# A change to a kernel

A Trainium2 kernel in raw Bass. Each change is traced through the code before it is run; then its result is given, and at the end why.

## The inputs

From the reference program:

~~~python
D_MODEL = 1024
BATCH = 1
SEQ = 256
DEPTH = 2
HEAD_DIM = 64
RET_HEADS = 4
RET_DK = 64
RET_DV = 128
DIL_HEADS = 4
SB_HEADS = 4
MIX_WIDTH = RET_HEADS * RET_DV + DIL_HEADS * HEAD_DIM + SB_HEADS * HEAD_DIM
IN_SIZES = (RET_HEADS * RET_DK, RET_HEADS * RET_DK, RET_HEADS * RET_DV, RET_HEADS * RET_DV,
            DIL_HEADS * HEAD_DIM, DIL_HEADS * HEAD_DIM, DIL_HEADS * HEAD_DIM,
            SB_HEADS * HEAD_DIM, SB_HEADS * HEAD_DIM, SB_HEADS * HEAD_DIM)
IN_WIDTH = sum(IN_SIZES)
D_FF = 2816
BLOCK = 128
RET_CHUNK = 128
WINDOWS = (128, 512, 2048)
DILATIONS = (1, 4, 16)
ROPE_THETA = 10000.0
ALPHA = (2.0 * DEPTH) ** 0.25
BETA = (8.0 * DEPTH) ** -0.25
LN_EPS = 1e-5
GN_EPS = 1e-6
FFN_RES = 0.5
N_MOD = 9
GRID_W = 64
CTX_LEN = 256
N_Q_HEADS = 8
N_KV_HEADS = 2
ATTN_WIDTH = N_Q_HEADS * HEAD_DIM
KV_WIDTH = N_KV_HEADS * HEAD_DIM
Q_BLOCK = 128
POOL_WINDOWS = (2, 4, 8, 16)
N_POOL_GROUPS = 4
POOL_GROUP_DIM = 128
CONV_WIDTH = D_MODEL
CONV_K = 3
def setup_inputs(seed=0):
    out = dict(first_inputs(seed))
    for name, value in second_inputs(seed + 1).items():
        if name != "x":
            out[name + "_2"] = value
    return out
def setup_inputs(seed=0):
    import zlib
    import numpy as np
    out = dict(_drawn_inputs(seed))
    spreads = {}
    factors = {'b_ada': 5.326,
     'ctx_2': 8.0,
     'c_ctx_2': 5.193,
     'b_mod_2': 8.0,
     'q_norm_g_2': 8.0,
     'k_norm_g_2': 8.0,
     'pool_scale_2': 8.0}
    for name, (base, spread) in spreads.items():
        noise = np.random.default_rng([zlib.crc32(name.encode()), seed]).standard_normal(out[name].shape)
        drawn = base * np.exp(spread * noise) if base else spread * noise
        out[name] = __import__('jax').numpy.asarray(drawn.astype(out[name].dtype))
    for name, factor in factors.items():
        out[name] = (out[name] * factor).astype(out[name].dtype)
    return out
~~~

## The kernel

This version passes the check below. Parts that the changes do not touch are left out, as marked.

~~~python
from contextlib import ExitStack
import numpy as np
import concourse.bass as bass
from concourse import mybir
F32 = mybir.dt.float32
R32 = mybir.dt.float32r
ALU = mybir.AluOpType
ACT = mybir.ActivationFunctionType
AX_X = mybir.AxisListType.X
P = 128
S = 256
TT = S // P
D = 1024
KC = D // P
# ... lines 15 to 59 left out
    def at(self, name, inst=0):
        return inst * len(self.names) + self.names.index(name) + 1
    def sig(self, name):
        assert self.names[self.next] == name, (self.names[self.next], name)
        self.next = (self.next + 1) % len(self.names)
        return self.s
def stack_constants():
# ... lines 67 to 70 left out
    out["ones"] = np.ones((P, P), np.float32)
    out["later"] = (i[:, None] > i[None, :]).astype(np.float32)
    out["strict"] = (i[:, None] < i[None, :]).astype(np.float32)
    lg = np.log1p(-np.exp2(-5.0 - np.arange(NH)))
# ... lines 75 to 110 left out
CONSTS = ("ident", "ones", "later", "strict", "decay", "windows", "closed", "rope1")
MIXER_ONLY = ("later", "strict", "decay", "windows", "closed", "rope1")
CONSTS2 = ("pool", "w_grp", "rope2", "qk_gain", "p_scale", "w_router", "conv_w", "slot_no")
def build(nc, A, out):
    with ExitStack() as ctx:
        def sb(name, shape):
            return ctx.enter_context(nc.sbuf_tensor(name, shape, F32))
        def sem(name):
            return ctx.enter_context(nc.semaphore(name))
        def steps(name, names):
            return Steps(sem(name), names)
# ... lines 122 to 161 left out
        rstd = sb("rstd", [P, 8])
# ... lines 163 to 165 left out
        K = {n: sb("k_" + n, list(A[n].shape)) for n in CONSTS if n not in MIXER_ONLY}
        k_mixer = sb("k_mixer", [P, 2048])
        at = 0
        for n in MIXER_ONLY:
            size = int(np.prod(A[n].shape[1:]))
            K[n] = k_mixer[:, at:at + size]
            at += size
        assert at == 2048
        K["decay"] = K["decay"].rearrange("p (h s) -> p h s", h=NH)
        K["rope1"] = K["rope1"].rearrange("p (n t k) -> p n t k", n=4, t=TT)
        psum = ctx.enter_context(nc.psum_tensor("psum", [P, 8, 512], F32))
# ... lines 177 to 258 left out
        mod_freed = [sem(f"mod_freed{s}") for s in range(2)]
        bias_landed = sem("mod_bias_landed")
        odd_bias = sem("odd_mixer_bias_landed")
        zeroed = sem("zeroed")
        cond_sig = sem("cond_sigmoid")
        pe_mod = sem("mod_acc_summed")
        cond_made = sem("conditions")
        cond_set = sem("cond_now_set")
        mod_taken = sem("mod_taken")
        mod_stored = sem("mod_stored")
        hi_gu = sem("gate_up_high")
        hi_d = sem("down_high")
        lo_gu = sem("gate_up_low")
        lo_d = sem("down_low")
        u_low = sem("uT_low")
        pe_gu = sem("pe_gate_up")
        act_silu = sem("act_silu")
        dve_h = sem("dve_hidden")
        pe_down = sem("pe_down")
        cols_landed = sem("shift_scale_landed")
        cols_ready = sem("scale_plus_one")
        rows_landed = sem("gate_landed")
        gain_landed = sem("ln_gain_landed")
        lnb_landed = sem("ln_bias_landed")
        lnb_late = sem("last_ln_bias_landed")
        x_gained = sem("x_times_gain")
        x_biased = sem("x_plus_bias")
        acc_t0 = sem("first_token_tile_summed")
        acc_half = sem("half_of_second_token_tile_summed")
        pn_var = sem("norm_variance")
        pn_sqrt = sem("norm_sqrt")
        tr_first = sem("uT_first_tile")
        pn_x = sem("x_tok_tiles")
        s_ctx = sem("ctx_loaded")
        ctx_cols = sem("ctx_shift_scale_landed")
        qm_clean = sem("qm_zeroed_again")
        tr_pe = sem("turned_banks")
# ... lines 296 to 306 stand in the diff
        m2_pe = steps("mix2_pe", "c0 c1 p00 p01 p10 p11 p02 p12 kT q pool0 pool1 S0 S1 grp0 grp1 T0 S2".split()
                      + sum([([f"T{n + 1}"] if n < 15 else []) + [f"V{n}"] + ([f"S{n + 3}"] if n < 13 else [])
                             for n in range(16)], [])
                      + ["yT0", "yT1", "out"])
        m2_act = steps("mix2_act", "c0 c1 p00 p01 p10 p11 rms p02 p12 kT q e0 e1 grp0 grp1 PT0".split()
                       + sum([([f"e{n + 1}"] if n < 15 else []) + [f"PT{n}"] for n in range(1, 16)], []) + ["yT0"])
        m2_dve = steps("mix2_dve", ["sq", "rope", "q", "pool0", "pool1"] + [f"max{n}" for n in range(16)]
                       + ["y", "yT1"])
        cv_pe = steps("conv_pe", sum([[f"f{fb}a", f"f{fb}"] for fb in range(KC)], []) + ["out"])
        cv_act = steps("conv_act", [f"f{fb}" for fb in range(KC)])
        cv_dve = steps("conv_dve", [f"f{fb}" for fb in range(KC)])
        conv_high = sem("conv_weights_high")
        conv_low = sem("conv_weights_low")
        r_pe = steps("router_pe", ["logits", "affT", "slotT"] + [f"g{k}" for k in range(KC)] + [f"s{k}" for k in range(KC)])
        r_act = steps("router_act", ["exp"] + [f"{a}{k}" for a in "gs" for k in (0, 2, 4, 6)])
        r_dve = steps("router_dve", ["max", "aff", "slot", "sel"] + [f"g{k}" for k in (1, 3, 5, 7)] + ["rest"]
                      + [f"s{k}" for k in (1, 3, 5, 7)])
        e_pe = steps("expert_pe", [f"k{k}" for k in range(KC)] + ["gT", "hT"] + [f"d{q}" for q in range(4)])
        e_out = sem("expert_output_added")
        e_set = sem("expert_tokens_and_gates_set")
        e_act = steps("expert_act", ["silu", "hT", "R"])
        e_dve = steps("expert_dve", ["h", "gT", "R"])
        FFN_TILES = 2 * LAYERS * TILES
        MIXIN_S, MIXOUT_S = (7, 0, 6, 1, 2), (3, 4, 5, 8)
        STEPS = 2 * PAIRS + 1
        LAYER_FILLS = [STEPS + 1] * 3 + [STEPS] * 3 + [3] + [2] * 5
        fills = [LAYERS * n for n in LAYER_FILLS]
        before = {}
        for phase, slots_, units in (("in", MIXIN_S, 1), ("out", MIXOUT_S, 1), ("moe0", range(SLOTS), 2 * EXPERTS),
                                     ("cin", range(SLOTS), 1), ("cout", range(4), 1),
                                     ("moe1", range(SLOTS), 2 * EXPERTS)):
            for s in slots_:
                before[phase, s] = fills[s]
                fills[s] += units - (2 if phase.startswith("moe") and KC - SPARE <= s < KC else 0)
        def ring_slot(b):
            return (b - SPARE) % KC
        def slot_landed(phase, s):
# ... lines 344 to 348 left out
        def _(sp):
# ... lines 350 to 394 left out
            def ffn_stream(l, k):
# ... lines 396 to 399 left out
                if k == 1:
                    for c in (2, 3):
                        mod_chunk(l * JOBS_LAYER + (FIRST_JOBS + 2 * PAIRS - 1), c, PAIRS - 1)
                    sp.wait_ge(m_pe.s, m_pe.at("out", l))
# ... lines 404 to 409 left out
            for l in range(LAYERS):
# ... lines 411 to 414 left out
                for u in range(MIX_USES):
# ... lines 416 to 422 left out
                    elif s >= 6:
                        last = u - 6 if u < MIX_IN_USES else s
                        sp.wait_ge(m_pe.s, m_pe.at(f"p{MIX_GROUPS[last // 2]}1", l))
# ... lines 426 to 435 left out
            sp.wait_ge(m_pe.s, m_pe.at("out", LAYERS - 1))
            for g in (2, 0, 1, 3, 4):
                s = MIXIN_S[g]
# ... lines 439 to 500 left out
            def m2_done(name):
                return m2_pe.s, m2_pe.at(name)
# ... lines 503 to 505 left out
            first_slots(0, [(s, m2_done("p12")) for s in MIXIN_S])
# ... lines 507 to 531 left out
        def _(pool):
# ... lines 533 to 570 left out
            for name in CONSTS:
                if name not in MIXER_ONLY:
                    pool.dma_start(K[name][:], A[name]).then_inc(s_const, 16)
# ... lines 574 to 576 left out
            for l in range(LAYERS):
                for k in range(3):
# ... lines 579 to 583 left out
                    if s == 0:
                        for name in MIXER_ONLY:
                            pool.dma_start(K[name], A[name]).then_inc(s_mixer_const, 16)
# ... lines 587 to 613 left out
        def _(pe):
            ident = K["ident"]
            def keep_running(bank, n):
                for _ in range(n):
                    pe.matmul(psum[:, bank, 0:256], ident[:, :], K["ones"][:, :].unsqueeze(1).to_broadcast([P, 2, P]),
                              start=True, stop=True, skip_group_check=True)
# ... lines 620 to 635 left out
            def mod_sum(job, bank=6, acc=mod_acc):
                pe.wait_ge(mod_freed[1], job * 2 + 2)
                pe.wait_ge(mod_taken, job)
                for q in range(4):
                    ins = pe.matmul(psum[32 * q:32 * q + 32, bank, 0:256], K["ones"][:, 0:32], acc[:, 256 * q:256 * q + 256],
# ... lines 641 to 651 left out
            def turn_tile(ready, t):
                pe.wait_ge(pn_x, ready)
                for kc in range(KC):
                    c = P * (kc % 4)
                    ins = pe.transpose(psum[:, 4 + 2 * t + kc // 4, c:c + P], x_tok[:, t, P * kc:P * kc + P], ident[:, :])
                    if kc % 4 == 3:
                        ins.then_inc(tr_pe, 1)
            def turn_tiles(first, waits=None):
                for t in range(TT):
                    if waits:
                        keep_running(0 if t else 7, waits[t])
                    turn_tile(first + t, t)
                if waits:
                    keep_running(0, waits[2])
# ... lines 666 to 668 left out
            def turned(inst):
                if inst in UT_TURNS:
                    pe.wait_ge(tr_first, 4 * UT_TURNS.index(inst) + 4)
                pe.wait_ge(tr_act, inst + 2)
# ... lines 673 to 711 left out
            def times_rows(src, at, t, blocks, order, halves=(0, 1)):
                for kc in blocks:
# ... lines 714 to 718 left out
            def mixer(l):
# ... lines 720 to 726 left out
                def project(g, t, bank, blocks=range(KC), turns=None):
                    for kc in blocks:
                        if turns is not None:
                            turned_first(turns, kc)
                        u = 2 * MIX_GROUPS.index(g) + kc // 4
                        s = slot(u) if kc % 4 == 0 else MIX_S[u]
                        ins = pe.matmul(psum[:, bank, :], uT[:, kc, P * t:P * t + P],
                                        part(W[:, s, :], 0, 4, 512)[:, kc % 4, :], start=(kc == 0), stop=(kc == KC - 1))
                    if blocks[-1] == KC - 1:
                        ins.then_inc(m_pe.sig(f"p{g}{t}"), 1)
                def row_sum(n):
                    mod_sum(l * JOBS_LAYER + (FIRST_JOBS + PAIRS + n), MIX_BANK[n], mix_acc[n])
                def heads_turned(g, bank):
# ... lines 740 to 744 left out
                    ins.then_inc(m_pe.sig(f"qk{g}"), 1)
                def scores(b):
# ... lines 747 to 755 left out
                            ins = pe.matmul(bk[:, S:3 * P], k_[:, P:S], q[:, P:S], start=True, stop=True)
                    ins.then_inc(m_pe.sig(f"A{b}"), 1)
                def second(b):
                    kind, hb = ATT[b]
                    bk = psum[:, 4 + 2 * (b % 2):6 + 2 * (b % 2), :]
                    if kind == DIL:
                        pe.wait_ge(m_dve.s, m_dve.at(f"p{b}", l))
                        for hh in range(2):
                            for c in range(3):
                                ins = pe.transpose(bk[:, hh, P * c:P * c + P], att[b % 2][:, hh, P * c:P * c + P], ident[:, :])
                    else:
                        pe.wait_ge(m_dve.s, m_dve.at(f"lk{b}", l))
                        for hh in range(2):
                            lk = stb_z[:, hh, :]
                            pe.matmul(bk[:, hh, 0:3 * P], K["later"][:, :], lk, start=True, stop=False, skip_group_check=True)
                            ins = pe.matmul(bk[:, hh, P:S], K["ones"][:, :], lk[:, S:3 * P], start=False, stop=True,
                                            skip_group_check=True)
                    ins.then_inc(m_pe.sig(f"B{b}"), 1)
                def values(b):
                    kind, hb = ATT[b]
                    if kind == DIL:
                        pe.wait_ge(m_act.s, m_act.at(f"PT{b}", l))
                    elif kind == STB:
                        pe.wait_ge(m_dve.s, m_dve.at(f"am{b}", l))
                    else:
                        pe.wait_ge(m_dve.s, m_dve.at(f"r{b}", l))
                    for hh in range(2):
                        h, w = 2 * hb + hh, VW[kind]
                        pT = dil_pT[:, hh, :] if kind == DIL else att[b % 2][:, hh, :]
                        v = proj[:, :, VCOL[kind] + w * h:VCOL[kind] + w * h + w]
                        if kind == RET:
                            o = [psum[:, 4 + t, w * h:w * h + w] for t in range(TT)]
                        else:
                            o = [psum[:, 1 + kind, S * t + w * h:S * t + w * h + w] for t in range(TT)]
                        pe.matmul(o[0], pT[:, 0:P], v[:, 0, :], start=True, stop=True)
                        pe.matmul(o[1], pT[:, P:S], v[:, 0, :], start=True, stop=False)
                        ins = pe.matmul(o[1], pT[:, S:3 * P], v[:, 1, :], start=False, stop=True)
                    ins.then_inc(m_pe.sig(f"C{b}"), 1)
# ... lines 794 to 813 stand in the diff
                pe.wait_ge(m_dve.s, m_dve.at("qk3", l))
                heads_turned(5, 7)
                scores(0)
                row_sum(2)
                project(0, 1, 1)
                pe.wait_ge(m_act.s, m_act.at("qk4", l))
                pe.wait_ge(m_dve.s, m_dve.at("qk5", l))
                scores(1)
                second(0)
                pe.wait_ge(m_act.s, m_act.at("ev00", l))
                project(1, 0, 0)
                values(0)
                scores(2)
                second(1)
                pe.wait_ge(m_act.s, m_act.at("ev01", l))
                project(1, 1, 1)
                pe.wait_ge(mod_taken, l * JOBS_LAYER + (FIRST_JOBS + 2 * PAIRS - 2))
                values(1)
                scores(3)
                second(2)
                pe.wait_ge(m_act.s, m_act.at("ev10", l))
                project(2, 0, 0)
                pe.wait_ge(m_dve.s, m_dve.at("y0", l))
                values(2)
                pe.wait_ge(m_dve.s, m_dve.at("rot0", l))
                heads_turned(0, 4)
                heads_turned(1, 5)
                pe.wait_ge(m_act.s, m_act.at("ev11", l))
                row_sum(3)
                second(3)
                pe.wait_ge(m_act.s, m_act.at("qk0", l))
                pe.wait_ge(m_dve.s, m_dve.at("qk1", l))
                scores(4)
                pe.wait_ge(m_dve.s, m_dve.at("y1", l))
                keep_running(3, 3)
                values(3)
                scores(5)
                pe.wait_ge(m_act.s, m_act.at("ev20", l))
                project(2, 1, 0)
# ... lines 853 to 862 left out
                y_turned(4)
                y_turned(6)
                values(4)
                values(5)
                order = (4, 5, 6, 7, 0, 1, 2, 3)
                at = {u: slot(MIX_IN_USES + u) for u in range(4)}
                pe.wait_ge(mod_taken, l * JOBS_LAYER + (FIRST_JOBS + 2 * PAIRS - 1))
                pe.wait_ge(tr_act, l * 4 + 4)
                times_rows(y_now, at, 0, (4, 5, 6, 7), order)
                times_rows(y_now, at, 1, (4, 5), order)
                pe.wait_ge(m_dve.s, m_dve.at("y", l))
                y_turned(0)
                y_turned(2)
                times_rows(y_now, at, 1, (6, 7), order)
                pe.wait_ge(tr_dve, l * 4 + 4)
                times_rows(y_now, at, 0, (0, 1, 2, 3), order).then_inc(acc_t0, 1)
                row_sum(4)
                times_rows(y_now, at, 1, (0, 1, 2, 3), order, (0,)).then_inc(acc_half, 1)
                times_rows(y_now, at, 1, (0, 1, 2, 3), order, (1,)).then_inc(m_pe.sig("out"), 1)
            for job in range(FIRST_JOBS):
                for c in range(4):
                    if 4 * job + c == 6:
                        pe.wait_ge(s_const, 16 * (len(CONSTS) - len(MIXER_ONLY)))
                        turn_tiles(1)
                        keep_running(3, 9)
                    if 4 * job + c == 7:
                        keep_running(3, 2)
                    mod_quarter(job, job, c, bank=job, first=job)
            for job in range(FIRST_JOBS):
                pe.wait_ge(mod_taken, job + 1)
                for h in range(2):
                    ins = pe.matmul(psum[:, 2, 8 * job + h:8 * job + 8:2], first_row[job][:, P * h:P * h + P], ident[:, 0:97:32],
                                    start=True, stop=True)
            ins.then_inc(pe_cols, 1)
            keep_running(3, 12)
            for l in range(LAYERS):
                if l:
# ... lines 900 to 923 stand in the diff
                    pe.wait_ge(m2_act.s, m2_act.at(f"c{b}"))
                for n, g in enumerate(((0, 1), (2,), (3, 4))[b]):
                    s = in_slot("in", MIXIN_S[g]) if t == 0 else MIXIN_S[g]
                    for kc in range(KC):
                        ins = pe.matmul(psum[:, 3 * t + b, 256 * n:256 * n + 256], uT[:, kc, P * t:P * t + P],
                                        part(W[:, s, :], 0, KC, 256)[:, kc, :], start=(kc == 0), stop=(kc == KC - 1))
                ins.then_inc(m2_pe.sig(f"p{t}{b}"), 1)
            pe.wait_ge(m2_act.s, m2_act.at("p12"))
            pe.wait_ge(m2_dve.s, m2_dve.at("rope"))
            for n, src in enumerate((ctx_kv[:, 0, 0:P], ctx_kv[:, 1, 0:P], proj2[:, 0, 512:640], proj2[:, 1, 512:640])):
                ins = pe.transpose(psum[:, 4, P * n:P * n + P], src, ident[:, :])
            ins.then_inc(m2_pe.sig("kT"), 1)
            for j in range(4):
                for t in range(TT):
                    c = S * (j % 2) + P * t
                    ins = pe.transpose(psum[:, 5 + j // 2, c:c + P], proj2[:, t, P * j:P * j + P], ident[:, :])
            ins.then_inc(m2_pe.sig("q"), 1)
            pe.wait_ge(s_const2, 16 * len(CONSTS2))
            for i in range(2):
                for g in (2 * i, 2 * i + 1):
                    for t in range(TT):
                        ins = pe.matmul(psum[:, 2 + i, S * (g % 2):S * (g % 2) + S], proj2[:, t, 768 + P * g:768 + P * g + P],
                                        pool_c[:, g, t, :], start=(t == 0), stop=(t == TT - 1))
                ins.then_inc(m2_pe.sig(f"pool{i}"), 1)
            pe.wait_ge(m2_act.s, m2_act.at("q"))
            pe.wait_ge(m2_dve.s, m2_dve.at("q"))
            def qk2(n):
                h, t = n // 2, n % 2
                pe.matmul(psum[:, 4 + n % 2, :], qm[:, 2 * (h % 4) + h // 4, P * t:P * t + P], kT2[:, :],
                          start=True, stop=True).then_inc(m2_pe.sig(f"S{n}"), 1)
            def prob_turned(n):
                pe.wait_ge(m2_act.s, m2_act.at(f"e{n}"))
                for c in range(4):
                    ins = pe.transpose(psum[:, 6 + n % 2, P * c:P * c + P], prob[:, n % 2, P * c:P * c + P], ident[:, :])
                ins.then_inc(m2_pe.sig(f"T{n}"), 1)
            qk2(0)
            qk2(1)
            for i in range(2):
                pe.wait_ge(m2_dve.s, m2_dve.at(f"pool{i}"))
                for g in (2 * i, 2 * i + 1):
                    ins = pe.matmul(psum[:, 2 + i, S * (g % 2):S * (g % 2) + S], w_grp[:, g, :], pooledT[:, g, :],
                                    start=True, stop=True)
                ins.then_inc(m2_pe.sig(f"grp{i}"), 1)
            prob_turned(0)
            qk2(2)
            for n in range(16):
                h, t = n // 2, n % 2
                if n < 15:
                    prob_turned(n + 1)
                pe.wait_ge(m2_act.s, m2_act.at(f"PT{n}"))
                kv = 128 + HD * (h // 4)
                for c, v in enumerate((ctx_kv[:, 0, kv:kv + HD], ctx_kv[:, 1, kv:kv + HD],
                                       proj2[:, 0, 512 + kv:512 + kv + HD], proj2[:, 1, 512 + kv:512 + kv + HD])):
                    ins = pe.matmul(psum[:, t, HD * h:HD * h + HD], probT[:, n % 2, P * c:P * c + P], v,
                                    start=(c == 0), stop=(c == 3))
                ins.then_inc(m2_pe.sig(f"V{n}"), 1)
                if n < 13:
                    qk2(n + 3)
            order = (4, 5, 6, 7, 0, 1, 2, 3)
            at = {u: in_slot("out", MIXOUT_S[u]) for u in (2, 3)}
            times_rows(lambda kc: uT[:, kc, :], at, 1, (4, 5, 6, 7), order)
            pe.wait_ge(m2_dve.s, m2_dve.at("y"))
            for b in range(2):
                for q in range(2):
                    for t in range(TT):
                        c = P * (2 * b + q)
                        ins = pe.transpose(psum[:, 4 + b, S * q + P * t:S * q + P * t + P], proj2[:, t, c:c + P], ident[:, :])
                ins.then_inc(m2_pe.sig(f"yT{b}"), 1)
            times_rows(lambda kc: uT[:, kc, :], at, 0, (4, 5, 6, 7), order)
            pe.wait_ge(m2_act.s, m2_act.at("yT0"))
            pe.wait_ge(m2_dve.s, m2_dve.at("yT1"))
            at.update({u: in_slot("out", MIXOUT_S[u]) for u in (0, 1)})
            times_rows(lambda kc: uT[:, kc, :], at, 0, (0, 1, 2, 3), order).then_inc(acc_t0, 1)
            times_rows(lambda kc: uT[:, kc, :], at, 1, (0, 1, 2, 3), order, (0,)).then_inc(acc_half, 1)
            times_rows(lambda kc: uT[:, kc, :], at, 1, (0, 1, 2, 3), order, (1,)).then_inc(m2_pe.sig("out"), 1)
# ... lines 999 to 1008 stand in the diff
                            turned_first(10 + 2 * layer, kc)
                        elif kc == 0:
                            pe.wait_ge(routed_act, layer + 1)
                        elif kc == 4:
                            pe.wait_ge(routed_dve, layer + 1)
                        elif kc == 2:
                            pe.wait_ge(tr_act, 10 + 2 * layer + 2)
                        elif kc == 6:
                            pe.wait_ge(tr_dve, 10 + 2 * layer + 2)
                        ins = pe.matmul(psum[:, 0, EXPERTS * t:EXPERTS * t + EXPERTS], uT[:, kc, P * t:P * t + P],
                                        part(w_router[:, layer, :], 0, KC, EXPERTS)[:, kc, :], start=(kc == 0), stop=(kc == KC - 1))
                ins.then_inc(r_pe.sig("logits"), 1)
                keep_running(1, 4)
                pe.wait_ge(r_dve.s, r_dve.at("aff", layer))
                for t in range(TT):
                    ins = pe.transpose(psum[0:EXPERTS, 5, P * t:P * t + P], routeT[:, t, EXPERTS:2 * EXPERTS], ident[:, :])
                ins.then_inc(r_pe.sig("affT"), 1)
                keep_running(1, 13)
                pe.wait_ge(r_dve.s, r_dve.at("slot", layer))
                for t in range(TT):
                    ins = pe.transpose(psum[:, 5, EXPERTS * t:EXPERTS * t + EXPERTS], route[0:EXPERTS, 3, P * t:P * t + P],
                                       ident[0:EXPERTS, 0:EXPERTS])
                ins.then_inc(r_pe.sig("slotT"), 1)
                keep_running(1, 1)
                pe.wait_ge(r_dve.s, r_dve.at("sel", layer))
                def gather_few(kc):
                    if kc == 7:
                        pe.wait_ge(r_act.s, r_act.at("g0", layer))
                    for t in range(TT):
                        ins = pe.matmul(psum[:, FEW_BANKS[kc], 0:FEW], x_tok[:, t, P * kc:P * kc + P], sel[:, t, 0:FEW],
                                        start=(t == 0), stop=(t == TT - 1))
                    ins.then_inc(r_pe.sig(f"g{kc}"), 1)
                def gate_up(e, first=False, extra=False):
                    if first:
                        for kc in range(3):
                            gather_few(kc)
                    else:
                        pe.wait_ge(e_set, e + (EXPERTS * layer + 1))
                    for b in range(KC):
# ... lines 1048 to 1055 left out
                        else:
                            s = b if first else ring_slot(b)
                            if not first and not extra and b >= 4:
                                keep_running(5, 2)
# ... lines 1060 to 1083 left out
                def down(e, first=False):
                    pe.wait_ge(e_act.s, e_act.at("hT", e + EXPERTS * layer))
                    for c in range(KC):
                        s = KC + c // 2
                        if c % 2 == 0:
                            if not first and c == 6:
                                keep_running(5, 1)
# ... lines 1091 to 1097 left out
                def added(e, first=False):
                    E = e + EXPERTS * layer
                    keep_running(5, 2)
# ... lines 1101 to 1153 left out
            at = {u: in_slot("cout", u) for u in range(4)}
# ... lines 1155 to 1163 left out
        def _(act):
# ... lines 1165 to 1169 left out
            def turn_tiles(inst, s, split=False):
# ... lines 1171 to 1179 left out
                ins.then_inc(tr_act, 1)
# ... lines 1181 to 1189 left out
            def root(s, t):
                act.wait_ge(pn_var, 2 * s + t + 1)
                if s in SQUARED or (s in HALVED and t == 0):
# ... lines 1193 to 1196 left out
                    act.activation(rstd[:, t:t + 1], var, ACT.Sqrt, bias=LN_EPS if s < 6 else NORM_EPS).then_inc(pn_sqrt, 1)
                else:
                    act.activation(rstd[:, t:t + 1], inv[:, t:t + 1], ACT.Sqrt).then_inc(pn_sqrt, 1)
            def norm_turn(s, inst, split=False):
                if s - 1 in EARLY:
                    act.activation(rstd[:, 0:1], K["ones"][:, 0:1], ACT.Sqrt)
# ... lines 1203 to 1253 left out
                if then is not None:
                    high_gate_up(*then, 0)
                silu(TILES - 1)
                if then is not None:
                    high_gate_up(*then, 1)
            def mixer(l):
                if l == 0:
                    act.wait_ge(s_mixer_const, 16 * len(MIXER_ONLY))
                def evacuate(g, t, bank):
                    act.wait_ge(m_pe.s, m_pe.at(f"p{g}{t}", l))
                    act.activation(proj[:, t, 512 * g:512 * g + 512], psum[:, bank, :], copy).then_inc(m_act.sig(f"ev{g}{t}"), 1)
                def row_out(n):
                    mod_row(l * JOBS_LAYER + (FIRST_JOBS + PAIRS + n))
                def heads(g, bank):
                    kind, hb = g // 2, g % 2
                    bk = psum[:, bank, :]
                    act.wait_ge(m_pe.s, m_pe.at(f"qk{g}", l))
                    for hh in range(2):
                        rows_ = slice(64 * hh, 64 * hh + 64)
                        act.activation(qm[rows_, NH * kind + 2 * hb + hh, :], bk[rows_, 0:S], copy)
                    act.activation(kT[:, 2 * kind + hb, :], bk[:, S:2 * S], copy).then_inc(m_act.sig(f"qk{g}"), 1)
                def exps(b):
                    act.wait_ge(m_dve.s, m_dve.at(f"max{b}", l))
                    for hh in range(2):
                        for t in range(TT):
                            blk = att[b % 2][:, hh, 0:P] if t == 0 else att[b % 2][:, hh, P:3 * P]
                            ins = act.activation(blk, blk, ACT.Exp, bias=neg_max[:, b // 2, 2 * hh + t:2 * hh + t + 1])
                    ins.then_inc(m_act.sig(f"exp{b}"), 1)
                def logs(b):
                    act.wait_ge(m_dve.s, m_dve.at(f"na{b}", l))
                    act.activation(stb_l, stb_l, ACT.Exp)
                    act.drain()
                    act.activation(stb_l, stb_l, ACT.Ln, bias=K["ones"][:, 0:1]).then_inc(m_act.sig(f"ln{b}"), 1)
                def p_turned(b):
                    act.wait_ge(m_pe.s, m_pe.at(f"B{b}", l))
                    act.activation(dil_pT, psum[:, 4 + 2 * (b % 2):6 + 2 * (b % 2), 0:3 * P], copy
                                   ).then_inc(m_act.sig(f"PT{b}"), 1)
                def stick(b):
# ... lines 1292 to 1299 stand in the diff
                row_out(0)
                evacuate(5, 1, 5)
                row_out(1)
                evacuate(0, 0, 0)
                heads(4, 6)
                exps(0)
                row_out(2)
                evacuate(0, 1, 1)
                logs(1)
                p_turned(0)
                evacuate(1, 0, 0)
                exps(2)
                stick(1)
                evacuate(1, 1, 1)
                p_turned(2)
                logs(3)
                act.wait_ge(m_pe.s, m_pe.at("C2", l))
                evacuate(2, 0, 0)
                heads(0, 4)
                stick(3)
                row_out(3)
                evacuate(2, 1, 0)
                for b in range(2):
                    act.wait_ge(tr_pe, (l * 4 + 2) * 4 + b + 1)
                    ins = act.activation(y_back[:, 2 * b:2 * b + 2, :], part(psum[:, 6 + b, :], 0, 2, S), copy)
                ins.then_inc(tr_act, 1)
                act.drain()
                act.activation(proj[:, :, RG:RG + 512], proj[:, :, RG:RG + 512], ACT.Silu).then_inc(m_act.sig("silu_g"), 1)
                act.wait_ge(m_dve.s, m_dve.at("gn_var", l))
                act.activation(rstd[:, :], rstd[:, :], ACT.Sqrt).then_inc(m_act.sig("gn_sqrt"), 1)
            act.wait_ge(s_cvec, 16)
            act.activation(cvec[:, 1, :, :], cvec[:, 0, :, :], ACT.Sigmoid).then_inc(cond_sig, 1)
            mod_row(0, first_row[0])
            high_gate_up(0, 0, 0)
            mod_row(1, first_row[1])
            act.wait_ge(s_const, 16 * (len(CONSTS) - len(MIXER_ONLY)))
            act.wait_ge(zeroed, 3)
            for l in range(LAYERS):
                if l == 0:
                    turn_first(0, 0)
                    turn_tiles(0, 0, split=True)
                    high_gate_up(0, 0, 1)
                else:
                    norm_turn(3, 4, split=True)
                ffn(l, 0)
                norm_turn(3 * l + 1, 4 * l + 1)
                mixer(l)
                for t in range(2):
                    high_gate_up(l, 1, t)
                norm_turn(3 * l + 2, 4 * l + 3, split=True)
                mod_row(l * JOBS_LAYER + (FIRST_JOBS + 2 * PAIRS - 1))
                ffn(l, 1, (1, 0) if l == 0 else None)
# ... lines 1352 to 1359 stand in the diff
                    kc = 2 * b + q
                    ins = act.activation(ctx_uT[:, kc, :], psum[:, 4 + b, S * q:S * q + S], copy, bias=ctx_mod[:, 0, kc:kc + 1],
                                         scale=ctx_mod[:, 1, kc:kc + 1])
            ins.then_inc(tr_act, 1)
            turn_first(9, 6)
            root(5, 1)
            turn_tiles(9, 6)
            for t in range(TT):
                act.wait_ge(m2_pe.s, m2_pe.at(f"c{t}"))
                act.activation(ctx_kv[:, t, :], psum[:, t, 0:256], copy).then_inc(m2_act.sig(f"c{t}"), 1)
            def columns_out(t, b):
                c, w = ((0, 512), (512, 256), (768, 512))[b]
                act.wait_ge(m2_pe.s, m2_pe.at(f"p{t}{b}"))
                act.activation(proj2[:, t, c:c + w], psum[:, 3 * t + b, 0:w], copy).then_inc(m2_act.sig(f"p{t}{b}"), 1)
            for t in range(TT):
                for b in range(2):
                    columns_out(t, b)
            act.wait_ge(m2_dve.s, m2_dve.at("sq"))
            act.activation(stats[:, 0:4, :], stats[:, 0:4, :], ACT.Sqrt).then_inc(m2_act.sig("rms"), 1)
            for t in range(TT):
                columns_out(t, 2)
            act.wait_ge(m2_pe.s, m2_pe.at("kT"))
            act.activation(kT2[:, :], psum[:, 4, :], copy).then_inc(m2_act.sig("kT"), 1)
            act.wait_ge(m2_pe.s, m2_pe.at("q"))
            act.wait_ge(qm_clean, 1)
            for j in (2, 3):
                for g in range(2):
                    rows_ = slice(64 * g, 64 * g + 64)
                    ins = act.activation(qm[rows_, 2 * j + g, :], psum[rows_, 6, S * (j % 2):S * (j % 2) + S], copy)
            ins.then_inc(m2_act.sig("q"), 1)
            def exp2(n):
                act.wait_ge(m2_dve.s, m2_dve.at(f"max{n}"))
                act.activation(prob[:, n % 2, :], psum[:, 4 + n % 2, :], ACT.Exp, bias=key_max[:, n:n + 1], scale=HD ** -0.5,
                               accum_out=den[:, n:n + 1]).then_inc(m2_act.sig(f"e{n}"), 1)
            exp2(0)
            for n in range(16):
                if n < 15:
                    exp2(n + 1)
                if n == 0:
                    for i in range(2):
                        act.wait_ge(m2_pe.s, m2_pe.at(f"grp{i}"))
# ... lines 1401 to 1403 left out
                act.wait_ge(m2_pe.s, m2_pe.at(f"T{n}"))
                act.activation(probT[:, n % 2, :], psum[:, 6 + n % 2, :], copy).then_inc(m2_act.sig(f"PT{n}"), 1)
            act.wait_ge(m2_pe.s, m2_pe.at("yT0"))
# ... lines 1407 to 1475 left out
        def _(dve):
# ... lines 1477 to 1516 left out
            def turn_tiles(inst, split=False, between=lambda: None):
# ... lines 1518 to 1536 left out
                if split:
                    dve.drain()
                    for h in (1, 0):
                        if h == 0:
                            dve.wait_ge(tr_act, inst + 2)
# ... lines 1542 to 1554 left out
            def norm(s, summed, alpha, res, eps, last=False):
# ... lines 1556 to 1574 left out
                def moments(t):
# ... lines 1576 to 1578 left out
                    dve.tensor_scalar(inv[:, t:t + 1], mv[:, t, 1:2], eps, None, add).then_inc(pn_var, 1)
                def mean(t):
# ... lines 1581 to 1583 left out
                    dve.tensor_scalar(m[:, 1:2], m[:, 0:1], -1.0 / (32 * D), None, mul).then_inc(pn_var, 1)
                    dve.tensor_scalar(mv[:, t, 0:1], m[:, 0:1], 1.0 / D, None, mul)
                def scaled(t):
                    dve.wait_ge(pn_sqrt, 2 * s + t + 1)
                    dve.reciprocal(inv[:, t:t + 1], rstd[:, t:t + 1])
# ... lines 1589 to 1678 left out
            def rotate(l, kind, table):
                for t in range(TT):
# ... lines 1681 to 1684 left out
                    c_, s_ = (K["rope1"][:, 2 * table + n, t, :] for n in range(2))
# ... lines 1686 to 1696 left out
            def mixer(l):
# ... lines 1698 to 1702 left out
                def rotated(table, kind, group):
                    dve.drain()
                    dve.wait_ge(m_act.s, m_act.at(f"ev{group}1", l))
                    rotate(l, kind, table)
                def heads(g, bank):
                    kind, hb = g // 2, g % 2
                    bk = psum[:, bank, :]
                    dve.wait_ge(m_pe.s, m_pe.at(f"qk{g}", l))
# ... lines 1711 to 1718 left out
                def maxima(b):
                    dve.wait_ge(m_pe.s, m_pe.at(f"A{b}", l))
                    a, closed = att[b % 2], K["closed"]
# ... lines 1722 to 1727 left out
                def weighted(b):
                    dve.wait_ge(m_act.s, m_act.at(f"exp{b}", l))
                    for hh in range(2):
                        a, d = att[b % 2][:, hh, :], den[:, 4 * (b // 2) + 2 * hh:4 * (b // 2) + 2 * hh + 2]
                        dve.scalar_tensor_tensor(a[:, 0:P], a[:, 0:P], 1.0, K["windows"][:, P:S], mul, mul, accum_out=d[:, 0:1])
                        ins = dve.scalar_tensor_tensor(a[:, P:3 * P], a[:, P:3 * P], 1.0, K["windows"][:, :], mul, mul,
                                                       accum_out=d[:, 1:2])
                    ins.then_inc(m_dve.sig(f"p{b}"), 1)
                def dil_out(b):
                    dve.wait_ge(m_pe.s, m_pe.at(f"C{b}", l))
# ... lines 1738 to 1746 left out
                def neg_abs(b):
                    dve.wait_ge(m_pe.s, m_pe.at(f"A{b}", l))
# ... lines 1749 to 1751 left out
                def mask_own(x):
                    dve.tensor_tensor(x[:, :, 0:P], x[:, :, 0:P], both(K["strict"][:, :], P), mul)
                    return dve.tensor_tensor(x[:, :, S:3 * P], x[:, :, S:3 * P], both(K["strict"][:, :], P), mul)
                def keeps(b):
                    dve.wait_ge(m_act.s, m_act.at(f"ln{b}", l))
# ... lines 1757 to 1761 left out
                def sticks(b):
                    dve.wait_ge(m_pe.s, m_pe.at(f"B{b}", l))
                    dve.tensor_tensor(att[b % 2], att[b % 2], pair(b), add).then_inc(m_dve.sig(f"s{b}"), 1)
                def stick_mask(b):
                    dve.wait_ge(m_act.s, m_act.at(f"a{b}", l))
                    mask_own(att[b % 2]).then_inc(m_dve.sig(f"am{b}"), 1)
                def stick_out(b):
                    dve.wait_ge(m_pe.s, m_pe.at(f"C{b}", l))
# ... lines 1770 to 1772 left out
                def decayed(b):
                    dve.wait_ge(m_pe.s, m_pe.at(f"A{b}", l))
                    h = 2 * ATT[b][1]
                    dve.tensor_tensor(att[b % 2][:, :, 0:S], pair(b)[:, :, 0:S], K["decay"][:, h:h + 2, :], mul)
                    dve.tensor_tensor(att[b % 2][:, :, S:3 * P], pair(b)[:, :, S:3 * P], K["decay"][:, h:h + 2, 0:P], mul
# ... lines 1778 to 1815 left out
                dve.wait_ge(m_pe.s, m_pe.at("C5", l))
# ... lines 1817 to 1823 left out
                dve.tensor_scalar(rstd[:, :], mv[:, :, 1], GN_EPS, None, add).then_inc(m_dve.sig("gn_var"), 1)
                dve.wait_ge(m_act.s, m_act.at("gn_sqrt", l))
                dve.reciprocal(rstd[:, :], rstd[:, :])
                dve.drain()
                for t in range(TT):
                    for h in range(NH):
                        n = NH * t + h
                        dve.tensor_scalar(y_tok[:, t, RDV * h:RDV * h + RDV], psum[:, 4 + t, RDV * h:RDV * h + RDV],
                                          mv[:, n, 0:1], rstd[:, n:n + 1], sub, mul)
                dve.drain()
                dve.wait_ge(m_act.s, m_act.at("silu_g", l))
# ... lines 1835 to 1840 left out
            for sem_ in (hi_gu, hi_d, lo_gu, lo_d, pe_gu, pe_down, act_silu, dve_h, tr_act, tr_dve, pe_mod):
# ... lines 1842 to 1855 left out
            for l in range(LAYERS):
# ... lines 1857 to 1862 left out
                columns(s + 1, (tr_act, 4 * l + 2))
# ... lines 1864 to 1870 left out
                columns(s + 2, (tr_act, 4 * l + 3))
                norm(s + 1, ((acc_t0, s + 2), (acc_half, l + 1), (m_pe.s, m_pe.at("out", l))), ALPHA, 1.0, LN_EPS)
# ... lines 1873 to 1876 left out
                columns(s + 3, (tr_act, 4 * l + 5))
# ... lines 1878 to 1915 left out
            dve.wait_ge(m2_pe.s, m2_pe.at("q"))
# ... lines 1917 to 1921 left out
            for i in range(2):
                dve.wait_ge(m2_pe.s, m2_pe.at(f"pool{i}"))
                dve.tensor_copy(pooledT[:, 2 * i:2 * i + 2, :], part(psum[:, 2 + i, :], 0, 2, S)).then_inc(m2_dve.sig(f"pool{i}"), 1)
            for n in range(16):
                dve.wait_ge(m2_pe.s, m2_pe.at(f"S{n}"))
# ... lines 1927 to 1929 left out
            dve.wait_ge(m2_pe.s, m2_pe.at("V15"))
# ... lines 1931 to 1937 left out
            dve.wait_ge(m2_pe.s, m2_pe.at("yT1"))
            dve.tensor_copy(uT[:, 2:4, :], part(psum[:, 5, :], 0, 2, S)).then_inc(m2_dve.sig("yT1"), 1)
            plus_bias(6)
            columns(7, (tr_act, 11))
            norm(6, ((acc_t0, 7), (acc_half, LAYERS + 1), (m2_pe.s, m2_pe.at("out"))), ALPHA, None, NORM_EPS)
# ... lines 1943 to 2060 left out
            columns(9, (tr_act, 13))
# ... lines 2062 to 2101 left out
~~~

## The check

Each version is built for the chip and then run in the instruction-level simulator with its race detector on. The run must end, and the outputs must be finite and agree with the reference within bounds. A version can fail by a data race, a semaphore race, a deadlock, NaN or inf, wrong values, a read of memory that it has not written, or a refusal by the build. The simulator fills memory that was never written with NaN and refuses most reads of bytes that still belong to an earlier tile.

## Change 1, to the kernel above

~~~diff
--- before.py
+++ after.py
@@ -296,11 +296,12 @@
         tr_act = sem("uT_half_act")
         tr_dve = sem("uT_half_dve")
         routed_act = sem("router_uT_quarter_act")
+        ctx_half = sem("context_uT_first_half")
         routed_dve = sem("router_uT_quarter_dve")
         s_out = sem("out_stored")
-        m_pe = steps("mixer_pe", "p30 p40 p31 p41 p50 qk2 p51 qk3 p00 qk4 qk5 A0 p01 A1 B0 p10 C0 A2 B1 p11 C1 A3 B2 p20 C2 "
+        m_pe = steps("mixer_pe", "p30 p31 p40 p41 p50 qk2 p51 qk3 p00 qk4 qk5 A0 p01 A1 B0 p10 C0 A2 B1 p11 C1 A3 B2 p20 C2 "
                      "qk0 qk1 B3 A4 C3 A5 p21 C4 C5 out".split())
-        m_act = steps("mixer_act", "ev30 ev40 ev31 ev41 ev50 qk2 ev51 ev00 qk4 exp0 ev01 ln1 PT0 ev10 exp2 a1 ev11 PT2 ln3 "
+        m_act = steps("mixer_act", "ev30 ev31 ev40 ev41 ev50 qk2 ev51 ev00 qk4 exp0 ev01 ln1 PT0 ev10 exp2 a1 ev11 PT2 ln3 "
                       "ev20 qk0 a3 ev21 silu_g gn_sqrt".split())
         m_dve = steps("mixer_dve", "rot1 qk3 qk5 max0 p0 na1 rot0 lk1 max2 s1 y0 am1 p2 y1 na3 lk3 y2 qk1 s3 r4 am3 r5 y3 "
                       "gn_var y".split())
@@ -794,20 +795,21 @@
                 project(3, 0, 0, range(4), 4 * l + 1)
                 turn_tile(6 * l + 4, 1)
                 project(3, 0, 0, range(4, KC), 4 * l + 1)
-                project(4, 0, 1)
                 turned(4 * l + 1)
-                project(3, 1, 6)
+                project(3, 1, 5)
+                project(4, 0, 6)
                 row_sum(0)
                 project(4, 1, 7)
+                pe.wait_ge(m_act.s, m_act.at("ev30", l))
                 project(5, 0, 4)
                 row_sum(1)
-                pe.wait_ge(m_act.s, m_act.at("ev31", l))
+                pe.wait_ge(m_act.s, m_act.at("ev40", l))
                 pe.wait_ge(m_dve.s, m_dve.at("rot1", l))
                 heads_turned(2, 6)
+                pe.wait_ge(m_act.s, m_act.at("ev31", l))
                 project(5, 1, 5)
                 pe.wait_ge(m_act.s, m_act.at("ev41", l))
                 heads_turned(3, 7)
-                pe.wait_ge(m_act.s, m_act.at("ev40", l))
                 project(0, 0, 0)
                 pe.wait_ge(m_act.s, m_act.at("ev51", l))
                 heads_turned(4, 6)
@@ -900,24 +902,33 @@
                     turn_tiles(6 * l + 1, (16, 0, 5))
                 turned(l * 4)
                 ffn(l, 0)
-                keep_running(7, 6)
+                keep_running(7, 9)
                 turn_tile(6 * l + 3, 0)
                 mixer(l)
                 turn_tiles(6 * l + 5, (1, 6, 5))
                 turned(l * 4 + 3)
                 ffn(l, 1)
             turn(ctx_tok, lambda t: (s_ctx, 16))
-            pe.wait_ge(tr_act, 10)
             def in_slot(phase, s):
                 pe.wait_ge(landed[s], slot_landed(phase, s))
                 return s
-            for t in range(TT):
-                turn_tile(13 + t, t)
-                s = in_slot("in", MIXIN_S[2]) if t == 0 else MIXIN_S[2]
-                for kc in range(KC):
+            s = in_slot("in", MIXIN_S[2])
+            def context(t, blocks):
+                for kc in blocks:
                     ins = pe.matmul(psum[:, t, 0:256], ctx_uT[:, kc, P * t:P * t + P], part(W[:, s, :], 0, KC, 256)[:, kc, :],
                                     start=(kc == 0), stop=(kc == KC - 1))
-                ins.then_inc(m2_pe.sig(f"c{t}"), 1)
+                return ins
+            pe.wait_ge(ctx_half, 1)
+            pe.wait_ge(pn_var, 11)
+            for t in range(TT):
+                context(t, range(4))
+            turn_tile(13, 0)
+            pe.wait_ge(tr_act, 10)
+            for t in range(TT):
+                context(t, range(4, KC)).then_inc(m2_pe.sig(f"c{t}"), 1)
+            keep_running(2, 4)
+            turn_tile(14, 1)
+            keep_running(2, 1)
             turned(9)
             for t, b in ((0, 0), (0, 1), (1, 0), (1, 1), (0, 2), (1, 2)):
                 if t == 0 and b < 2:
@@ -999,10 +1010,9 @@
             def experts(layer):
                 for t in range(TT):
                     if t:
-                        keep_running(1, 1)
+                        keep_running(1, 2)
                     turn_tile(15 + 4 * layer + t, t)
-                    if t:
-                        keep_running(1, 1)
+                    keep_running(1, 1)
                     order = (0, 1, 4, 5, 2, 3, 6, 7) if t else range(KC)
                     for kc in order:
                         if t == 0:
@@ -1292,8 +1302,8 @@
                     act.wait_ge(m_dve.s, m_dve.at(f"s{b}", l))
                     act.activation(att[b % 2], att[b % 2], ACT.Exp).then_inc(m_act.sig(f"a{b}"), 1)
                 evacuate(3, 0, 0)
-                evacuate(4, 0, 1)
-                evacuate(3, 1, 6)
+                evacuate(3, 1, 5)
+                evacuate(4, 0, 6)
                 evacuate(4, 1, 7)
                 evacuate(5, 0, 4)
                 heads(2, 6)
@@ -1352,8 +1362,10 @@
             act.wait_ge(ctx_cols, 32)
             act.activation(ctx_mod[:, 1, :], ctx_mod[:, 1, :], copy, bias=K["ones"][:, 0:1])
             act.drain()
+            act.activation(rstd[:, 2:3], K["ones"][:, 0:1], ACT.Sqrt)
             for b in range(4):
                 if b == 2:
+                    ins.then_inc(ctx_half, 1)
                     root(5, 0)
                 act.wait_ge(tr_pe, 4 * 8 + b + 1)
                 for q in range(2):
~~~

### Trace

1. The diff, hunk by hunk.
 - Semaphores: adds `ctx_half`, and swaps p31/p40 in `m_pe` and ev31/ev40 in `m_act`.
 - PE mixer: p31 moves from bank 6 to 5 and p40 from bank 1 to 6. The ev40 and ev31 waits move, and an ev30 wait is added.
 - PE layer loop: `keep_running(7, 6)` becomes 9. The context matmuls on banks 0 and 1 are split into kc 0-3 and kc 4-7, with new waits on `ctx_half` and `pn_var` 11, and fillers go to bank 2.
 - Experts: the fillers on bank 1 change.
 - ACT mixer: evacuation order and banks follow the PE.
 - ACT context: a Sqrt is written to `rstd[:, 2:3]`, and `ctx_half` is incremented.

2. Step names. `sig` asserts the order at build time. The PE now issues p30, p31, p40, p41, p50, qk2, p51, qk3, which matches the string. ACT issues ev30, ev31, ev40, ev41, ev50, qk2, which also matches. In instance 0, `at("ev31")` is now 2 and `at("ev40")` is 3. Each semaphore is raised by one engine in this order. No assert fires.

3. Do banks 5 and 6 still hold turned tiles when p31 and p40 start? `turn_tile(..., 0)` writes banks 4 and 5, and tile 1 writes 6 and 7. `turned(4 * l + 1)` precedes both projects and waits `tr_act >= 4l+3`; its remaining lines are left out but unchanged. The old code wrote banks 6, 7 and 4 behind this same call, and bank 5 soon after.

4. Reuse of bank 5. `project(5, 1, 5)` overwrites p31. Just before it stands `pe.wait_ge(m_act.s, m_act.at("ev31", l))`, and ev40 (3) has been met already. ACT reads bank 5 in `evacuate(3, 1, 5)`. Closed.

5. Reuse of bank 6. `heads_turned(2, 6)` overwrites p40, and the wait before it is now ev40, which implies ev31. `rot1` was and is waited, and DVE's `rotated` waits on the ev of tile 1 of its group. With group 3 first in order, ev31 implies ev30. Bank 7: ev41 before `heads_turned(3, 7)`.

6. Banks 0 and 1 later. `project(0, 0, 0)` loses its ev40 wait, but ev41 is 4 and covers ev30. `project(0, 1, 1)` now finds bank 1 unused by the PE since the FFN sum. That sum was read before tile 0 was published in `pn_x`, so DVE's read of bank 1 is ordered. `row_sum(0)` and `row_sum(1)` use `MIX_BANK`, whose value is left out. The only new tenancy during them is p31 in bank 5, where the old code wrote p51 shortly after `row_sum(1)`. Nothing printed shows a clash.

7. Weights. SP frees group slots on `p{MIX_GROUPS[last // 2]}1`. With group 3 in front, p31 at 2 covers both uses of its weights (p30, p31), and p41 at 4 covers both of group 4's. The swap does not release a slot early. Deadlock question: ev30 before `project(5, 0, 4)` needs only p30, already issued. No cycle.

8. Context turn. ACT evacuates banks 4 to 7 for b = 0..3, and kc = 2b+q. At b == 2, `ins` is the activation for b=1, q=1, kc=3. So `ctx_half` = 1 means kc 0-3 are in `ctx_uT` and banks 4 and 5 are read; ACT is strict FIFO by the Trainium skill's TensorE page. `context(t, range(4))` reads kc 0..3 only, and `turn_tile(13, 0)` writes banks 4 and 5 only. For kc 4..7 the PE first waits `tr_act` 10, raised by the last b=3 activation. Both halves are covered.

9. Open accumulation groups. Banks 0 and 1 each take start at kc=0 and stop at kc=7, with transposes to banks 4 and 5 in between. The Trainium skill's PSUM page says `first_mm` clears only its own bank's bits, so neither group clears the other. `c0` and `c1` rise in order after kc=7.

10. Are banks 0 and 1 free at `pn_var` 11? 11 = 2*5+0+1, token tile 0 of norm 5. The printed code gives tile 0 to banks 0 and 1: `keep_running(0 if t else 7, ...)` writes bank 0 before tile 1 is turned, and `experts` writes bank 1 before its second tile. Variance or sum of a tile needs the whole sum taken out of PSUM first, on in-order DVE. The exact instructions in `norm` are left out; the dependence of the value supports the order.

11. `keep_running(2, 4)` comes before `turn_tile(14, 1)` waits `pn_x` 14. Bank 2 should hold half 0 of tile 1. Has DVE read it? The facts held by the PE are `pn_x` 13 and `tr_act` 10. `acc_half` exists so that DVE can take half of tile 1 early, naturally between `mean(0)`/`moments(0)` and `scaled(0)`, which waits on ACT's root. In that order `pn_x` 13 follows the bank 2 read. The lines of `norm` that decide this (1556 to 1574, 1589 on) are left out, so the order stays unconfirmed. No printed line shows the opposite order. The filler's data is never read: p02 later starts bank 2 anew. `keep_running(2, 1)` after tile 14 is after `pn_x` 14.

12. Table warm-up. `rstd` is [P, 8], so column 2 exists, and `K["ones"]` was waited for through `s_const`. Norm 5 uses columns t = 0, 1. The mixer's use of all eight columns ended before the `out` sum of layer 1, which ACT has passed through later norm waits. Identity, which `copy` stands for, sits in every table set by the Trainium skill's ScalarE page, so the following context copies stay right.

13. `in_slot("in", 6)` now precedes `turn_tile(13, 0)`. Its fill stands behind SP's wait on the mixer's `out` of layer 1; some of SP's lines are left out, and no printed wait ties it to tile 13. `pn_var` 11 needs the FFN sums already issued, and ACT's b=0,1 need from the PE only instructions already issued, the earlier `turn` among them. No cycle.

14. Experts. `keep_running(1, 1)` at t=0 follows `turn_tile(15 + 4 * layer, 0)`, hence `pn_x` of tile 0, so bank 1 has been read. Logits are in bank 0. The other count is one more filler in the same bank. `keep_running(7, 9)` only lengthens an existing filler.

15. Weighing. The mixer swap closes on ev31, ev40 and `turned`; the context split closes on `ctx_half`, `tr_act` 10 and `pn_var` 11. The riskiest access is the filler in bank 2 before `pn_x` 14. The line that closes it, as far as the print allows, is `turn_tile(13, 0)`'s `pe.wait_ge(pn_x, ready)`, if DVE takes half of tile 1 first. Should that fail, the result is a data race in bank 2. The forecast is a pass with that reservation.

Verdict before the run: it passes the check (chance of passing: 70 in 100).

### Result

The version failed with a data race.

~~~text
PsumBankConflict: PSUM bank conflict (core 0): PE WRITE(psum) and the earlier DVE READ(psum) both use PSUM bank 2, partitions 0-31, and nothing orders them: the earlier instruction is DVE instruction #1201 and engine PE is only synchronized with DVE instructions through #1200.
Prior Instruction I-8604 : DVE TensorTensor wait:S[pe_down]>=89 out=[dt.float32@tmp_set+1024:[[2048, 128], [1, 1024]]] in=[dt.float32@psum_set+1024:[[4096, 128], [1, 1024]], dt.float32@gate_att_set:[[2048, 128], [1, 1024]]] op=AluOpType.mult 
Current Instruction I-3906 :  PE Matmult out=[dt.float32@psum_set+1024:[[4096, 128], [1, 256]]] in=[dt.float32@k_ones_set:[[128, 128], [0, 2], [1, 128]], dt.float32@k_ident_set:[[128, 128], [1, 128]]] start_tensor_calc=True stop_tensor_calc=True tile_size=(128, 128) tile_position=(0, 0) 
~~~

## Trying a fix

The Matmult (I-3906) reads `k_ones` and `k_ident` and writes 256 columns of psum from element 1024, which is 2 * 512: bank 2. It is likely `keep_running(2, 4)`, added before `turn_tile(14, 1)`. The other side (I-8604, DVE #1201) multiplies 1024 elements from 1024, banks 2 and 3 together, after `pe_down` 89. So token tile 1 is taken whole; the half-by-half read that step 11 supposed does not happen here. After `turn_tile(13, 0)` the PE holds `pn_x` 13 and knows DVE only through #1200. `pn_x` 14 would cover the read, but is waited inside `turn_tile(14, 1)`. The filler needs a drained bank: bank 7 was released by `tr_act` 10, and the next transposes overwrite it. Waiting earlier would empty the filler of purpose. `keep_running(2, 1)` follows `pn_x` 14 and may stay.

~~~diff
--- before.py
+++ after.py
@@ -927,5 +927,5 @@
             for t in range(TT):
                 context(t, range(4, KC)).then_inc(m2_pe.sig(f"c{t}"), 1)
-            keep_running(2, 4)
+            keep_running(7, 4)
             turn_tile(14, 1)
             keep_running(2, 1)
~~~

After `tr_act` 10, ACT has read the context from banks 6 and 7, so the filler in bank 7 meets no reader. `turn_tile(14, 1)` follows on the same engine and overwrites the bank before `tr_pe` announces it. No count or wait changes. Bank 2 is next written after `pn_x` 14. The remaining risk is a later fault in the experts' fillers on bank 1, though tile 0's `pn_x` wait precedes them. Chance of passing: 88 in 100.

The patched version passed the check.

The run confirms that the reported race is gone and that nothing else fails the check; the patched version was not run on a chip. The patch altered only the call `keep_running(2, 4)`, so the reported write, which the try called likely to be that call, did come from it. The patch cures the fault: the four filler matmuls stay in place, now in a bank whose last reader is covered by `tr_act` 10, and no wait is added. It gives up no part of the change. The other fillers need no mending.

## Why change 1 failed

The deciding rule is that two engines' accesses to one PSUM bank and quadrant need an order, whether or not the data is used. It comes from the PSUM page that step 9 names.

Before the change, PE's next write to the bank was the p02 projection, after both calls of `turn_tile(13 + t, t)`; the second call's wait covered DVE's read.

A chip is exposed too (not run). That page measured PE write against VectorE read as `PSUM_COLLISION` with wrong data, and an early filler would replace unread FFN sums.

The trace in hindsight. Step 11 went wrong. It asked the right question, then argued from `acc_half` that DVE takes half of tile 1 before `scaled(0)`. The printed calls give `acc_half` to the norms after a mixer: `norm(s + 1, ((acc_t0, s + 2), (acc_half, l + 1), ...` and `norm(6, ...)`. Norm 5 follows `ffn(l, 1)`, so that argument does not reach it.

The printed PE code also showed the pattern: just before tile 1's `pn_x`, `turn_tiles` fills bank 0 (`0 if t else 7`) and `experts` fills bank 1, both banks of tile 0. Every wait on norm 5's DVE signals ahead of the new filler is for tile 0. An order that no wait supplies should have counted as missing, so step 15's closing line, `pe.wait_ge(pn_x, ready)` at 13, closes nothing for bank 2.

Step 10's use of `pn_var` 11 concerns banks 0 and 1, and the patched version keeps it.

To carry over. When a matmul is added or moved ahead of a wait, even a filler whose result nobody reads, check that every other engine's earlier access to its PSUM bank and quadrants is already ordered before it. A signal for tile 0 does not cover DVE's later read of tile 1's banks, and a half-tile semaphore used by one norm says nothing of another.
